# A change to a kernel

A Trainium2 kernel in Tile. Each change is traced through the code before it is run; then its result is given, and at the end why.

## The inputs

From the reference program:

~~~python
D_MODEL = 1024
BATCH = 1
SEQ = 1024
DEPTH = 1
DEC_BATCH = 1
DEC_SEQ = 1024
PAST_LEN = 128
ATT_HEADS = 8
HEAD_DIM = 64
ATT_WIDTH = ATT_HEADS * HEAD_DIM
SSM_WIDTH = D_MODEL - ATT_WIDTH
SSM_GROUP_CH = 16
SSM_GROUPS = SSM_WIDTH // SSM_GROUP_CH
SSM_STATE = 64
MIX_WIDTH = ATT_WIDTH + SSM_WIDTH
IN_COLS = 3 * ATT_WIDTH + SSM_WIDTH
D_FF = 4 * D_MODEL
PLE_DIM = 256
NUM_BUCKETS = 32
REL_MAX_DISTANCE = 1024
DIL_WINDOWS = (128, 512, 2048)
DIL_RATES = (1, 4, 16)
DT_MIN = 0.001
DT_MAX = 0.1
RMS_EPS = 1e-6
NEG_INF = -1e30
kernel_name = 'hybrid_s5_dilated_attention_encoder'
_first_inputs = setup_inputs
_narrow_inputs = setup_inputs
~~~

The reference program's inputs, by name, type and shape:

~~~text
x_prompt: float32 [1, 1024, 1024]
x_sample: float32 [1, 1024, 1024]
p_prompt: float32 [1, 1, 1024, 256]
p_sample: float32 [1, 1, 1024, 256]
rel_bias: float32 [32, 8]
g_mix: float32 [1, 1024]
w_in: float32 [1, 1024, 2048]
ssm_a_re: float32 [1, 2, 32, 64]
ssm_a_im: float32 [1, 2, 32, 64]
ssm_log_dt: float32 [1, 2, 32]
ssm_b_re: float32 [1, 2, 32, 64, 16]
ssm_b_im: float32 [1, 2, 32, 64, 16]
ssm_c_re: float32 [1, 2, 32, 16, 64]
ssm_c_im: float32 [1, 2, 32, 16, 64]
ssm_d: float32 [1, 32, 16]
w_glu: float32 [1, 512, 512]
b_glu: float32 [1, 512]
g_att_out: float32 [1, 512]
g_ssm_out: float32 [1, 512]
w_out: float32 [1, 1024, 1024]
g_mlp: float32 [1, 1024]
w_mlp1: float32 [1, 1024, 4096]
w_mlp2: float32 [1, 4096, 1024]
g_ple: float32 [1, 1024]
w_ple_gate: float32 [1, 1024, 1024]
w_ple_proj: float32 [1, 256, 1024]
g_final: float32 [1024]
~~~

## The kernel

This version passes the check below. Parts that the changes do not touch are left out, as marked.

~~~python
import math
from contextlib import ExitStack
import concourse.bass as bass
import concourse.tile as tile
from concourse import mybir
from concourse._compat import with_exitstack
from concourse.masks import make_identity
F32 = mybir.dt.float32
F32R = mybir.dt.float32r
BF16 = mybir.dt.bfloat16
I32 = mybir.dt.int32
AF = mybir.ActivationFunctionType
ALU = mybir.AluOpType
PSUM = bass.MemoryType.PSUM
P = 128
S = 1024
D = 1024
NG = 32
NCK = 128
# ... lines 20 to 47 left out
    W = NG
    def t(name, shape=None):
# ... lines 50 to 56 left out
    pst = ps.tile([P, 4, P], F32, tag="gp", name="p_ps")
# ... lines 58 to 70 left out
    sg = t("p_sg", [1])
# ... lines 72 to 125 left out
    for src, pv, pwt in ((pw_re, pv_re, pwt_re), (pw_im, pv_im, pwt_im)):
# ... lines 127 to 157 left out
class Ssm:
    def __init__(self, nc, tabs, pool, ps, pk, ident, b_re, b_im, c_re, c_im, d, mask16, u_scr, y_scr):
        self.nc, self.tabs, self.pool, self.ps, self.pk, self.ident = nc, tabs, pool, ps, pk, ident
        self.io = (b_re, b_im, c_re, c_im, d)
        self.mask16, self.u_scr, self.y_scr = mask16, u_scr, y_scr
        self.st = {}
    def t(self, name, shape, tag=None, bufs=1):
# ... lines 165 to 170 left out
        sh = [P, 4, 8, 16]
# ... lines 172 to 178 left out
        _, _, _, _, pwt_re, pwt_im, _, fre, fim = self.tabs
# ... lines 180 to 192 left out
        sh = [P, 4, 16, 8]
# ... lines 194 to 202 left out
        u, _, wt = self.st["in", b]
# ... lines 204 to 206 left out
            pw = self.ps.tile([P, 4, P], F32, tag="gp", name="s_pw")
# ... lines 208 to 219 left out
                pb = self.ps.tile([P, 2, 256], F32, tag="gp", name="s_pb")
# ... lines 221 to 234 left out
        for src, dst in ((t1, bre), (bim, t2)):
# ... lines 236 to 253 left out
        ps, ident = self.pk, self.ident
        _, _, c_re, c_im, d = self.io
        _, _, pv_re, pv_im, _, _, _, _, _ = self.tabs
# ... lines 257 to 271 left out
        sh = [P, 4, 10, 16]
# ... lines 273 to 320 left out
    def turn(self, x, name):
        o = self.t(name, [4, P])
        self.nc.scalar.copy(o.rearrange("p g (h s) -> p g s h", h=16), x)
        return o
# ... lines 325 to 328 left out
        _, bim, t1, _ = self.st["h", b]
# ... lines 330 to 333 left out
            py = self.ps.tile([P, 2, 256], F32, tag="gp", name="s_py")
# ... lines 335 to 342 left out
    def step(self, b):
        if b == 0:
            self.tables(0)
            self.inputs(0)
            self.outputs(0)
        self.head(b)
        self.back(b)
        self.shifts(b)
        if b < 7:
            self.inputs(b + 1)
            self.outputs(b + 1)
        self.tail(b)
        if b < 7:
            self.tables(b + 1)
def rstd_newton(nc, ss, n_feat, shape, tags, names):
    v = nc.vector
    a, r, q = (pl.tile([P] + shape, F32, tag=tag, name=names + x) for (pl, tag), x in zip(tags, "arq"))
    v.tensor_scalar(a, ss, 1.0 / n_feat, 1e-6, op0=ALU.mult, op1=ALU.add)
    v.tensor_scalar(r.bitcast(I32), a.bitcast(I32), -0.5, 1597463007.0, op0=ALU.mult, op1=ALU.add)
    for _ in range(3):
        if shape == [1]:
            v.scalar_tensor_tensor(q, r, a, r, op0=ALU.mult, op1=ALU.mult)
        else:
            v.tensor_tensor(q, r, r, op=ALU.mult)
            v.tensor_tensor(q, q, a, op=ALU.mult)
        v.tensor_scalar(q, q, -0.5, 1.5, op0=ALU.mult, op1=ALU.add)
        v.tensor_tensor(r, r, q, op=ALU.mult)
    return r
class Act:
    def __init__(self, pool, halves=(0, 1)):
        self.pool = pool
        self.hi, self.lo = {}, {}
        for th in halves:
            self.half(th)
    def half(self, th):
        for kq in range(2):
            for d, n in ((self.hi, "h"), (self.lo, "l")):
                d[kq, th] = self.pool.tile([P, 4, 512], F32R, tag="act", name=f"act{n}{kq}{th}")
# ... lines 381 to 385 left out
    def put(self, nc, kq, T, ps):
        c = slice(P * (T % 4), P * (T % 4) + P)
        hi, lo = self.hi[kq, T // 4][:, :, c], self.lo[kq, T // 4][:, :, c]
        nc.scalar.copy(hi, ps)
        return nc.vector.tensor_tensor(lo, ps, hi.bitcast(F32), op=ALU.subtract)
def mm3(nc, out, l, r, first, last):
    nc.tensor.matmul(out, l[0], r[0], start=first, stop=False)
    nc.tensor.matmul(out, l[1], r[0], start=False, stop=False)
    nc.tensor.matmul(out, l[0], r[1], start=False, stop=last)
class Weights:
    def __init__(self, nc, raw, pool, lo_eng):
        self.nc, self.raw, self.pool, self.lo_eng = nc, raw, pool, lo_eng
    def load(self, src, shape, eng=None):
        nc = self.nc
        eng = eng or self.lo_eng
        w = self.raw.tile([P] + shape, F32, tag="raw", name="wraw")
        hi = self.pool.tile([P] + shape, F32R, tag="wh", name="whi")
        lo = self.pool.tile([P] + shape, F32R, tag="wl", name="wlo")
        nc.sync.dma_start(out=w, in_=src)
        nc.scalar.copy(hi, w)
        eng.tensor_tensor(lo, w, hi.bitcast(F32), op=ALU.subtract)
        return hi, lo
    def cols(self, w, c0, nk=8, eng=None):
        return self.load(w[:, c0:c0 + P].rearrange("(k p) c -> p k c", p=P), [nk, P], eng)
    def rows(self, w, k0, c0, width=512):
        return self.load(w[P * k0:P * k0 + 2 * P, c0:c0 + width].rearrange("(k p) c -> p k c", p=P), [2, width])
def tok_rows(ap, T):
    return ap[P * T:P * T + P]
# ... lines 414 to 427 stand in the diff
    ma = pool.tile([8, NL], F32, name="ma")
    ln = pool.tile([8, NL], F32, name="ln")
    nc.sync.dma_start(out=oh, in_=onehot)
    nc.sync.dma_start(out=ma, in_=maskadd)
    nc.vector.memset(rb, 0.0)
    nc.sync.dma_start(out=rb[0:32, 0:8], in_=rel_bias)
    for i in range(2):
        c = slice(448 * i, 448 * i + 448)
        pl = ps.tile([P, 448], F32, tag="gp", name="b_ps")
        nc.tensor.matmul(pl, rb, oh[:, c], start=True, stop=True)
        nc.vector.tensor_tensor(ln[:, c], pl[0:8], ma[:, c], op=ALU.add)
    nc.sync.dma_start(out=lines, in_=ln)
def rstd_rows(nc, small, srcs, n, junks):
    m = len(srcs)
    ss = small.tile([P, m], F32, tag="ss", name="ss")
    for i, src in enumerate(srcs):
        nc.scalar.activation(junks[i], src, AF.Square, accum_out=ss[:, i:i + 1])
    return rstd_newton(nc, ss, n, [m], [(small, "na"), (small, "nr"), (small, "nq")], "n")
def norm_to_act(nc, small, ps, tag, ident, act, T0, srcs, dsts, gbc, nk=8, junks=None):
    r = rstd_rows(nc, small, srcs, nk * P, junks or dsts)
    last = None
    for t, (src, dst) in enumerate(zip(srcs, dsts)):
        nc.vector.scalar_tensor_tensor(dst, src, r[:, t:t + 1], gbc, op0=ALU.mult, op1=ALU.mult)
        for kq in range(nk // 4):
            pt = ps.tile([P, 4, P], F32, tag=tag, name="n_ps")
# ... lines 453 to 455 left out
            last = act.put(nc, kq, T0 + t, pt)
    return last
class PhaseA:
    def __init__(self, nc, tc, ctx, early, g_mix, w_in, ident, scr):
        self.nc, self.w_in, self.ident, self.scr = nc, w_in, ident, scr
        self.wraw = early
        def pool(name, bufs, **k):
            return ctx.enter_context(tc.tile_pool(name=name, bufs=bufs, reuse_waits="tile", **k))
        self.actp = pool("Aa", 8)
        self.wp = pool("Aw", 5)
        self.zp = pool("Az", 4)
        self.sm = pool("As", 4)
        self.pg = pool("Ag", 3, space=PSUM)
        self.pp = pool("Agp", 2, space=PSUM)
        self.gbc = early.tile([P, 2, 640], F32, tag="bt", name="gmix", bufs=1).rearrange("p a b -> p (a b)")[:, 0:D]
        self.g_mix = g_mix
        self.last = None
        self.W = Weights(nc, self.wraw, self.wp, nc.vector)
    def norm(self, x, xp, groups=(4, 4), loads={}):
# ... lines 475 to 477 left out
        for T in range(8):
# ... lines 479 to 485 left out
        T = 0
        for n in groups:
            junks = [xp.tile([P, D], BF16, tag="junk", name="junk", bufs=1) for _ in range(n)]
# ... lines 489 to 492 left out
    def moved(self, act, store):
        dr = self.scr["act"]
        tiles = [d[kq, th] for th in range(2) for d in (act.hi, act.lo) for kq in range(2)]
        for i, t in enumerate(tiles):
            t = t.bitcast(F32).rearrange("p k c -> p (k c)")
            if store:
                self.nc.sync.dma_start(out=dr[i], in_=t)
            else:
                self.nc.sync.dma_start(out=t, in_=dr[i])
        return act
# ... lines 503 to 509 left out
    def u(self, s, act, wbs):
        nc, scr = self.nc, self.scr
        for th in range(2):
            for f in range(4):
                o = self.fm(act, th, wbs[f])
                us = self.zp.tile([P, 8, 64], F32, tag="z", name="us")
                nc.scalar.copy(us, o.rearrange("p (c s) -> p s c", s=8))
                nc.sync.dma_start(out=scr["u"][8 * f:8 * f + 8, :, :, s, 64 * th:64 * th + 64]
                                  .rearrange("g h s c -> (g h) s c"), in_=us)
    def wqk(self, pp):
        return [(nm, i, 2 * pp + k, self.W.cols(self.w_in, 512 * i + P * (2 * pp + k)))
                for k in range(2) for i, nm in enumerate(("zq", "zk"))]
    def qk(self, s, act, between):
        nc, scr = self.nc, self.scr
        for pp in range(2):
            ws = self.wqk(pp)
            for th in range(2):
                between(2 * pp + th)
                c = slice(512 * th, 512 * th + 512)
                for nm, i, p, wb in ws:
                    o = self.fm(act, th, wb)
# ... lines 531 to 536 stand in the diff
        for T in range(8):
            if between and T == 4:
                between()
            o = self.pg.tile([P, 512], F32, tag="g", name="ag")
            for k in range(8):
                wb = wbs[k // 2]
                mm3(nc, o, act.lhs(k, T), (wb[0][:, k % 2], wb[1][:, k % 2]), k == 0, k == 7)
            z = self.zp.tile([P, 512], F32, tag="z", name="zv")
            nc.scalar.copy(z, o)
            dst = scr["zv", s]
            nc.sync.dma_start(out=dst[64 + P * T:64 + P * T + P], in_=z)
            if T == 0:
# ... lines 549 to 554 stand in the diff
        self.early = early
# ... lines 556 to 576 stand in the diff
                return ld.tile(shape, dt, tag=name, name=name)
            return self.early.tile(shape, dt, tag=tag, name=name, bufs=3 if tag == "raw" else 1)
        with self.tc.high_priority(offset=FIRST_AHEAD if n == 0 else LOAD_AHEAD):
# ... lines 580 to 776 stand in the diff
        self.ident, self.scr, self.g = ident, scr, g
        if load:
            nc.sync.dma_start(out=g, in_=io["g_att_out"].partition_broadcast(P))
    def put(self, nc, kq, T, ps):
        o = self.pool.tile([P, 4, P], F32, tag=self.tag, name="ato")
        nc.scalar.copy(o, ps)
        nc.sync.dma_start(out=self.scr["mixa", self.s][:, :, P * T:P * T + P].rearrange("f p c -> p f c"), in_=o)
    def run(self, s, T0, n):
        nc = self.nc
        self.s = s
        ats = []
        for t in range(n):
            at = self.pool.tile([P, 512], F32, tag=self.tag, name="att")
            nc.sync.dma_start(out=at, in_=self.scr["att", s][T0 + t])
# ... lines 791 to 796 stand in the diff
        self.b = {}
    def half(self, i):
        for j in range(2):
            self.b[i, j] = self.pool.tile([P, 4, 512], F32, tag="act", name=f"blk{i}{j}")
    def put(self, nc, kq, T, ps):
        return nc.scalar.copy(self.b[T // 4, kq][:, :, P * (T % 4):P * (T % 4) + P], ps)
class PhaseC:
    def __init__(self, nc, tc, ctx, bp, io, ident, scr):
        self.nc, self.tc, self.io, self.ident, self.scr = nc, tc, io, ident, scr
        self.bp = bp
        def pool(name, bufs, **k):
            return ctx.enter_context(tc.tile_pool(name="C" + name, bufs=bufs, reuse_waits="tile", **k))
        self.sp = pool("s", 2, side="right")
        self.ops = pool("o", 3, side="right")
# ... lines 811 to 814 left out
        self.gp = pool("g", 1)
        self.sm = pool("n", 4)
# ... lines 817 to 822 left out
    def norm(self, h, gb, a, i):
        a.half(i)
        fts = [self.sp.tile([P, D], F32, tag="s", name="ft") for _ in range(4)]
        junks = [self.gp.tile([P, D], BF16, tag="junk", name="junk") for _ in range(4)]
        norm_to_act(self.nc, self.sm, self.pm1, "m1", self.ident, a, 4 * i, h[4 * i:4 * i + 4], fts, gb, 8, junks)
    def split(self, pool, tag, src, shape, lo_eng):
        hi = pool.tile([P] + shape, F32R, tag=tag[0], name="hi")
        lo = pool.tile([P] + shape, F32R, tag=tag[1], name="lo")
        self.nc.scalar.copy(hi, src)
        lo_eng.tensor_tensor(lo, src, hi.bitcast(F32), op=ALU.subtract)
# ... lines 833 to 845 left out
    def strassen(self, A, s1, B, t2, read, end=(range(4),)):
# ... lines 847 to 868 left out
    def rows(nc, w, r0, pool, tag):
# ... lines 870 to 873 left out
    def first(cls, nc, bp, io, scr, s):
        A = {}
        for j, nm in enumerate(("mixa", "ssm")):
# ... lines 877 to 891 left out
        return self.bp.tile([P, 4, 512], F32, tag=tag, name="x_" + tag)
    def into_h(self, h, u2, new, last, half=None):
# ... lines 894 to 898 left out
        dst = {1: [(0, 0)], 2: [(0, 0)], 6: [], 5: [(0, 1), (4, 1)], 3: [(0, 1)], 7: [(4, 1), (4, 0)], 4: [(4, 0)]}
# ... lines 900 to 914 left out
    def run(self, s, x, p, y, first=None):
        nc, io, scr, ident = self.nc, self.io, self.scr, self.ident
        v = nc.vector
        pm1 = self.pm1
        A, B = first or self.first(nc, self.bp, io, scr, s)
# ... lines 920 to 922 left out
        for j, nm in enumerate(("mixa", "ssm")):
            A[1, j] = self.mixed(nc, self.actp, "act", scr, s, 1, nm)
        h = []
        for T in range(8):
# ... lines 927 to 935 left out
        for ch in range(8):
            hid = [self.bp.tile([P, 2, 2, 512], F32, tag=f"a{i}", name=f"hid{i}") for i in range(2)]
            def weights(blk):
                ws = []
                for kq in range(2):
                    w = self.raw.tile([P, 4, P], F32, tag="raw", name="w1")
                    nc.sync.dma_start(out=w, in_=io["w_mlp1"][512 * kq:512 * kq + 512, 512 * ch + P * blk:512 * ch + P * blk + P]
                                      .rearrange("(k p) c -> p k c", p=P))
                    ws.append(self.split(self.wp, ("w", "w"), w, [4, P], nc.gpsimd))
                return ws
# ... lines 946 to 1012 left out
            if s == 0 and ch < 7:
                if ch == 0:
                    N = AttNorm(nc, self.raw, "raw", self.sm, pm1, "m1", ident, self.gvec(io["g_att_out"], 512), io, scr)
# ... lines 1016 to 1021 left out
            junks = [self.gp.tile([P, D], BF16, tag="junk", name="junk") for _ in Ts]
# ... lines 1023 to 1026 left out
        def gated(i, T, l, pre):
# ... lines 1028 to 1030 left out
            for k in range(2):
                hi, lo = pa[T // 4, k]
                mm3(nc, o2, (hi[:, tc_], lo[:, tc_]), (wph[:, k, c], wpl[:, k, c]), k == 0, k == 1)
            sg = self.raw.tile([P, 512], F32, tag="raw", name="sg")
# ... lines 1035 to 1057 left out
def encoder_kernel(ctx, tc, io, y_prompt, y_sample):
    nc = tc.nc
    c = ctx.enter_context(tc.tile_pool(name="const", bufs=1))
    ident = c.tile([P, P], F32, name="ident")
    make_identity(nc, ident)
    ones = c.tile([P, P], F32, name="ones")
    nc.gpsimd.memset(ones, 1.0)
    m16 = c.tile([16, 16], F32, name="m16")
    scr = {"u": tc.dram_tile([NG, 16, 8, 2, NCK], F32, name="u_scr"),
           "y": tc.dram_tile([NG, 16, 8, 2, NCK], F32, name="y_scr"),
           "act": tc.dram_tile([8, P, 2048], F32, name="act_scr"),
           "lines": tc.dram_tile([8, NL], F32, name="lines")}
    for s in range(2):
        scr["zv", s] = tc.dram_tile([1152, 512], F32, name=f"zv{s}")
        scr["att", s] = tc.dram_tile([8, P, 512], F32, name=f"att{s}")
        scr["mixa", s] = tc.dram_tile([4, P, S], F32, name=f"mixa{s}")
        scr["ssm", s] = tc.dram_tile([4, P, S], F32, name=f"ssm{s}")
# ... lines 1075 to 1080 stand in the diff
        right = ExitStack()
        keep = right.enter_context(tc.tile_pool(name="keep", bufs=1, side="right"))
        early = ab.enter_context(tc.tile_pool(name="early", bufs=3, reuse_waits="tile"))
        with ExitStack() as as_:
            A = PhaseA(nc, tc, as_, early, io["g_mix"], io["w_in"], ident, scr)
            ps_gp = A.pp
            with tc.tile_pool(name="prep", bufs=1, side="right", reuse_waits="tile") as prep:
                with (tc.tile_pool(name="x", bufs=8, side="right", reuse_waits="tile") as xp,
                      tc.tile_pool(name="Ap", bufs=3, space=PSUM, reuse_waits="tile") as A.pt):
                    wbs = []
                    eng = nc.gpsimd
                    def gain():
                        nc.sync.dma_start(out=A.gbc, in_=io["g_mix"].partition_broadcast(P))
                    def more(*fs):
                        wbs.extend(A.wu(f, eng) for f in fs)
                    act = A.norm(xs[1], xp, STARTS, {1: gain, 4: lambda: more(0), 6: lambda: more(1), 8: lambda: more(2, 3)})
                    after = A.last
                    A.moved(act, True)
                    A.u(1, act, wbs)
                    act = A.norm(xs[0], xp)
                    A.u(0, act, [A.wu(f, eng) for f in range(4)])
                nc.sync.dma_start(out=m16, in_=io["m16"])
                hold = ab.enter_context(ExitStack())
                hold.enter_context(tc.issue_after(after.ins if hasattr(after, "ins") else after))
                tabs = ssm_params(nc, keep, prep, ps_gp, ident, io["ssm_a_re"], io["ssm_a_im"], io["ssm_log_dt"],
                                  *ssm_in, m16)
                bias_lines(nc, prep, ps_gp, io["rel_bias"], io["onehot"], io["maskadd"], scr["lines"])
                hold.close()
            ssmp = right.enter_context(tc.tile_pool(name="ssm", bufs=1, side="right", reuse_waits="tile"))
            pk = as_.enter_context(tc.tile_pool(name="Ak", bufs=3, space=PSUM, reuse_waits="tile"))
            M = Ssm(nc, tabs, ssmp, ps_gp, pk, ident, *ssm_in, m16, scr["u"], scr["y"])
            M.step(0)
            A.v(0, act, lambda: M.step(1))
            A.qk(0, act, lambda p: M.step(2 + p) if p < 3 else None)
            act = A.moved(Act(A.actp), False)
            A.qk(1, act, lambda p: M.step(5 + p) if p < 3 else None)
            A.v(1, act)
# ... lines 1118 to 1141 stand in the diff
            C.run(s, xs[s], ps_[s], ys[s], first if s == 0 else None)
_INS = ["x_prompt", "x_sample", "p_prompt", "p_sample", "rel_bias", "g_mix", "w_in", "ssm_a_re", "ssm_a_im",
        "ssm_log_dt", "ssm_b_re", "ssm_b_im", "ssm_c_re", "ssm_c_im", "ssm_d", "w_glu", "b_glu", "g_att_out",
        "g_ssm_out", "w_out", "g_mlp", "w_mlp1", "w_mlp2", "g_ple", "w_ple_gate", "w_ple_proj", "g_final"]
_STEPS = (1, 2, 3, 4, 5, 6, 7, 8, 15, 27, 50, 91, 166, 305, 559)
def _constants():
    import numpy as np
    def bucket(rel):
        return sum(abs(rel) >= t for t in _STEPS) + (16 if rel > 0 else 0)
    onehot = np.zeros((P, NL), np.float32)
    mask = np.full((NL,), NEG, np.float32)
# ... lines 1153 to 1164 left out
    return onehot, np.ascontiguousarray(np.broadcast_to(mask, (8, NL))), np.eye(16, dtype=np.float32)
# ... lines 1166 to 1173 left out
    arrays, io = {}, {}
# ... lines 1175 to 1179 left out
        elif name not in ("rel_bias", "g_final", "onehot", "maskadd", "m16"):
            ap = ap[0]
        io[name] = ap
# ... lines 1183 to 1187 left out
~~~

## The check

Each version is built for the chip and then run in the instruction-level simulator with its race detector on. The run must end, and the outputs must be finite and agree with the reference within bounds. A version can fail by a data race, a semaphore race, a deadlock, NaN or inf, wrong values, a read of memory that it has not written, or a refusal by the build. The simulator fills memory that was never written with NaN and refuses most reads of bytes that still belong to an earlier tile. Tile gives a tile its slot at its first write; tiles of one tag take their slots in the order in which the code first writes them, while other ready work may be reordered; a deadlock over slots is found when the kernel is built.

## Change 1, to the kernel above

~~~diff
--- before.py
+++ after.py
@@ -414,14 +414,10 @@
 NL = 896
 LOAD_AHEAD = 300
 FIRST_AHEAD = 2500
-FIRST_AT = 7
 STARTS = (2, 2, 4)
 U_DVE = (1, 3)
 U_AT = {6: [(0, 1)], 3: [(4, 1)], 7: [(4, 0)]}
-GLU_END = 4
-ATT_AT = 5
-JOIN_AT = 2
-GLU_AT = (1, 3)
+GLU_LATE = 6
 def bias_lines(nc, pool, ps, rel_bias, onehot, maskadd, lines):
     oh = pool.tile([P, NL], F32, name="oh")
     rb = pool.tile([P, P], F32, name="rb")
@@ -531,6 +527,9 @@
                     z = self.zp.tile([P, 512], F32, tag="z", name="z")
                     nc.scalar.activation(z, o, AF.Copy, scale=0.125 if i == 0 else 1.0)
                     nc.sync.dma_start(out=scr[nm, s, p][:, c], in_=z)
+                    zr = self.zp.tile([P, 4, P], F32, tag="z", name="zr")
+                    nc.scalar.activation(zr, o.rearrange("p (f r) -> p r f", r=4), AF.Copy, scale=0.125 if i == 0 else 1.0)
+                    nc.sync.dma_start(out=scr[nm + "r", s, p][:, :, P * th:P * th + P], in_=zr)
     def v(self, s, act, between=None):
         nc, scr = self.nc, self.scr
         wbs = [self.W.rows(self.w_in, 2 * i, 1024) for i in range(4)]
@@ -549,6 +548,7 @@
                 nc.sync.dma_start(out=dst[0:64], in_=z[0:64])
             if T == 7:
                 nc.sync.dma_start(out=dst[1088:1152], in_=z[64:128])
+WAITS = "waits"
 class PhaseB:
     def __init__(self, nc, tc, ctx, early, ident, scr):
         self.nc, self.tc, self.ident, self.scr = nc, tc, ident, scr
@@ -556,21 +556,39 @@
         def pool(name, bufs, **k):
             return ctx.enter_context(tc.tile_pool(name=name, bufs=bufs, reuse_waits="tile", **k))
         self.ld = [pool("Bl0", 1)]
-        self.sp = pool("Bs", 5)
+        self.sp = pool("Bs", 7)
         self.ptp = pool("Bpt", 4)
         self.op = pool("Bo", 2)
         self.ap = pool("Ba", 1)
         self.sm = pool("Bsm", 2)
-        self.np = pool("Bn", 5)
         self.ld.append(pool("Bl1", 1))
-        self.ps_s = pool("Bps", 3, space=PSUM)
+        self.ps_s = pool("Bps", 4, space=PSUM)
         self.ps_o = pool("Bpo", 1, space=PSUM)
-        self.ps_g = pool("Bpg", 1, space=PSUM)
         self.ps_t = pool("Bpt2", 2, space=PSUM)
         self.ps_x = pool("Bpx", 1, space=PSUM)
-        self.open = None
-    def load(self, s, p, n):
+        self.tasks, self.queue, self.busy, self.normed = [], [], False, False
+        self.pairs, self.pss, self.sbs, self.pts = {}, {}, {}, {}
+    def take(self, name, first=False, half=0):
+        me = object()
+        self.queue.insert(0 if first else len(self.queue), me)
+        while self.busy or self.queue[0] is not me or self.half not in (0, half):
+            yield WAITS
+        self.queue.pop(0)
+        return self.bank(name)
+    def bank(self, name):
+        self.busy = True
+        return self.ps_x.tile([P, 4, P], F32, tag="px", name=name)
+    def give(self):
+        self.busy = False
+    def between(self, half):
+        self.half = half
+        said = [(t, next(t, self)) for t in list(self.tasks)]
+        said = [(t, next(t, self) if x is WAITS and not self.busy else x) for t, x in said]
+        ended = [t for t, x in said if x is self]
+        self.tasks = [t for t in self.tasks if t not in ended]
+    def load(self, n):
         nc, scr = self.nc, self.scr
+        s, p = n // 4, n % 4
         ld = self.ld[n % 2]
         def first(shape, dt, tag, name):
             if n % 2:
@@ -580,197 +598,303 @@
             q, k = (first([P, S], F32, "raw", nm) for nm in "qk")
             for t, nm in ((q, "zq"), (k, "zk")):
                 nc.sync.dma_start(out=t, in_=scr[nm, s, p])
-            zv = scr["zv", s][:, P * p:P * p + P]
-            vc = ld.tile([P, 4, 2, P], F32, tag="vc", name="vc")
-            for r in range(4):
-                nc.sync.dma_start(out=vc[:, r], in_=zv[64:1088].rearrange("(f m r) e -> r m f e", m=P, r=4)[r])
-            v64 = ld.tile([P, 9, P], F32, tag="v64", name="v64")
-            nc.sync.dma_start(out=v64, in_=zv.rearrange("(j m) e -> m j e", m=P))
             bt = first([P, 2, 640], F32, "bt", "bt")
             lines = scr["lines"]
             for h in range(2):
                 o = lines.offset + (2 * p + h) * NL
                 nc.sync.dma_start(out=bt[:, h, 0:256], in_=bass.AP(lines.tensor, o + 513, [[1, P], [1, 256]]))
                 nc.sync.dma_start(out=bt[:, h, 256:640], in_=bass.AP(lines.tensor, o + 1, [[1, P], [1, 384]]))
-        return vc, v64, q, k, bt
-    def pair(self, s, p, n):
-        nc, ident = self.nc, self.ident
-        v = nc.vector
-        vc, v64, q, k, bt = self.load(s, p, n)
-        sta = self.sm.tile([P, 2, 2, 8], F32, tag="sta", name="sta")
-        stb = self.sm.tile([P, 4, 2, 2, 2], F32, tag="stb", name="stb")
-        ota = self.op.tile([P, S], F32, tag="ota", name="ota")
-        otb = self.op.tile([P, S], F32, tag="otb", name="otb")
-        for blk in range(8):
-            if blk == JOIN_AT and self.open:
-                self.join()
-            isA, b = blk < 4, blk % 4
-            po = self.ps_o.tile([P, 256], F32, tag="po", name="po")
-            pss = [self.ps_s.tile([P, 2, 256], F32, tag="ps", name="pss") for _ in range(2)]
-            sbs = [self.sp.tile([P, 2, 256], F32, tag="sb", name="sb") for _ in range(2)]
-            pts = []
-            def cols(u):
-                i = 2 * b + u
-                return slice(64 if isA and i == 0 else 0, 192 if isA and i == 7 else 256)
-            for u in range(2):
-                w = cols(u)
-                for h in range(2):
-                    r = slice(64 * h, 64 * h + 64)
-                    if isA:
-                        i = 2 * b + u
-                        ql = q[r, P * i:P * i + P]
-                        kr = k[r, P * i - 64 + w.start:P * i - 64 + w.stop]
-                    else:
-                        ql = q[r, 512 * u + b:512 * u + b + 509:4]
-                        kr = k[r, b:S:4]
-                    nc.tensor.matmul(pss[h][:, u, w], ql, kr, start=True, stop=True)
+            zv = scr["zv", s][:, P * p:P * p + P]
+            v64 = ld.tile([P, 9, P], F32, tag="v64", name="v64")
+            nc.sync.dma_start(out=v64, in_=zv.rearrange("(j m) e -> m j e", m=P))
+            qr, kr = (ld.tile([P, 4, 256], F32, tag=nm, name=nm) for nm in ("qr", "kr"))
+            for t, nm in ((qr, "zqr"), (kr, "zkr")):
+                nc.sync.dma_start(out=t, in_=scr[nm, s, p])
+            vc = ld.tile([P, 4, 2, P], F32, tag="vc", name="vc")
+            for r in range(4):
+                nc.sync.dma_start(out=vc[:, r], in_=zv[64:1088].rearrange("(f m r) e -> r m f e", m=P, r=4)[r])
+        d = self.pairs[n] = dict(q=q, k=k, qr=qr, kr=kr, vc=vc, v64=v64, bt=bt)
+        return d
+    def some(self, n, what):
+        d = self.pairs[n]
+        if what not in d:
+            assert n - 2 not in self.pairs
+            pool, shape = {"sta": (self.sm, [2, 2, 8]), "stb": (self.sm, [4, 2, 2, 2]), "ota": (self.op, [S]),
+                           "otb": (self.op, [S])}[what]
+            d[what] = pool.tile([P] + shape, F32, tag=what, name=what)
+        return d[what]
+    @staticmethod
+    def cols(blk, u):
+        return slice(64 if blk == u == 0 else 0, 192 if blk == 3 and u else 256)
+    def scores(self, g):
+        n, blk = g // 8, g % 8
+        if n not in self.pairs:
+            self.load(n)
+        d, b = self.pairs[n], blk % 4
+        self.pss[g] = pss = [self.ps_s.tile([P, 2, 256], F32, tag="ps", name="pss") for _ in range(2)]
+        for u in range(2):
+            w = self.cols(blk, u)
             for h in range(2):
-                sb = sbs[h]
-                for u in range(2):
-                    w = cols(u)
-                    if isA:
-                        i = 2 * b + u
-                        bias = bt[:, h, 0:256][:, ::-1][:, w]
-                        nm, dn = sta[:, 0, h, i:i + 1], sta[:, 1, h, i:i + 1]
-                    else:
-                        bias = bt[:, h, 256 + P * u:512 + P * u][:, ::-1]
-                        nm, dn = stb[:, b, 0, h, u:u + 1], stb[:, b, 1, h, u:u + 1]
-                    if w.start:
-                        nc.gpsimd.memset(sb[:, u, 0:w.start], 0.0)
-                    if w.stop < 256:
-                        nc.gpsimd.memset(sb[:, u, w.stop:256], 0.0)
-                    v.tensor_tensor_reduce(out=sb[:, u, w], in0=pss[h][:, u, w], in1=bias, op0=ALU.add, op1=ALU.min,
-                                           scale=-1.0, scalar=1e30, accum_out=nm)
-                    nc.scalar.activation(sb[:, u, w], sb[:, u, w], AF.Exp, bias=nm, scale=-1.0, accum_out=dn)
-                pt = self.ps_t.tile([P, 4, P], F32, tag="pt", name="pt")
-                for u in range(2):
-                    for kt in range(2):
-                        slot = 2 * u + kt if isA else 2 * kt + u
-                        nc.tensor.transpose(pt[:, slot], sb[:, u, P * kt:P * kt + P], ident)
-                pT = self.ptp.tile([P, 4, P], F32, tag="pT", name="pT")
-                (v.tensor_copy if h else nc.scalar.copy)(pT, pt)
-                pts.append(pT)
-            if isA:
-                seq = [(v64[:, 2 * b + 1], slice(1, 3), slice(0, 256)), (v64[:, 2 * b], slice(0, 1), slice(0, 128)),
-                       (v64[:, 2 * b + 2], slice(3, 4), slice(128, 256))]
+                r = slice(64 * h, 64 * h + 64)
+                if blk < 4:
+                    i = 2 * b + u
+                    ql = d["q"][r, P * i:P * i + P]
+                    kr = d["k"][r, P * i - 64 + w.start:P * i - 64 + w.stop]
+                else:
+                    ql = d["qr"][r, b, P * u:P * u + P]
+                    kr = d["kr"][r, b]
+                self.nc.tensor.matmul(pss[h][:, u, w], ql, kr, start=True, stop=True)
+    def stats(self, g, h, u):
+        n, blk = g // 8, g % 8
+        if blk < 4:
+            st, i = self.some(n, "sta"), 2 * blk + u
+            return [st[:, j, h, i:i + 1] for j in range(2)]
+        st = self.some(n, "stb")
+        return [st[:, blk - 4, j, h, u:u + 1] for j in range(2)]
+    def reduced(self, g, h):
+        nc, blk = self.nc, g % 8
+        bt = self.pairs[g // 8]["bt"]
+        self.sbs[g, h] = sb = self.sp.tile([P, 2, 256], F32, tag="sb", name="sb")
+        for u in range(2):
+            w = self.cols(blk, u)
+            if blk < 4:
+                bias = bt[:, h, 0:256][:, ::-1][:, w]
             else:
-                seq = [(vc[:, b, kt], slice(2 * kt, 2 * kt + 2), slice(0, 256)) for kt in range(2)]
-            for m_, (vv, sl, oc) in enumerate(seq):
-                for h in range(2):
-                    r = slice(64 * h, 64 * h + 64)
-                    nc.tensor.matmul(po[r, oc], vv[:, r], pts[h][:, sl].rearrange("p a c -> p (a c)"),
-                                     start=m_ == 0, stop=m_ == len(seq) - 1)
-            if isA:
-                nc.scalar.copy(ota[:, 256 * b:256 * b + 256], po)
-            else:
-                nc.scalar.copy(otb[:, b:S:4], po)
-        sx = self.sm.tile([P, 4, 2, 2, 2], F32, tag="sx", name="sx")
+                bias = bt[:, h, 256 + P * u:512 + P * u][:, ::-1]
+            if w.start:
+                nc.vector.memset(sb[:, u, 0:w.start], 0.0)
+            if w.stop < 256:
+                nc.vector.memset(sb[:, u, w.stop:256], 0.0)
+            nc.vector.tensor_tensor_reduce(out=sb[:, u, w], in0=self.pss[g][h][:, u, w], in1=bias, op0=ALU.add, op1=ALU.min,
+                                           scale=-1.0, scalar=1e30, accum_out=self.stats(g, h, u)[0])
+    def exponent(self, g, h):
+        sb = self.sbs[g, h]
+        for u in range(2):
+            w = self.cols(g % 8, u)
+            nm, dn = self.stats(g, h, u)
+            self.nc.scalar.activation(sb[:, u, w], sb[:, u, w], AF.Exp, bias=nm, scale=-1.0, accum_out=dn)
+    def turn(self, g, h):
+        sb = self.sbs.pop((g, h))
+        self.pts[g, h] = pt = self.ps_t.tile([P, 4, P], F32, tag="pt", name="pt")
+        for u in range(2):
+            for kt in range(2):
+                slot = 2 * u + kt if g % 8 < 4 else 2 * kt + u
+                self.nc.tensor.transpose(pt[:, slot], sb[:, u, P * kt:P * kt + P], self.ident)
+    def fetch(self, g, h):
+        pT = self.ptp.tile([P, 4, P], F32, tag="pT", name="pT")
+        (self.nc.vector.tensor_copy if h else self.nc.scalar.copy)(pT, self.pts[g, h])
+        self.pts[g, h] = pT
+    def values(self, g):
+        n, blk = g // 8, g % 8
+        d, b = self.pairs[n], blk % 4
+        po = self.ps_o.tile([P, 256], F32, tag="po", name="po")
+        if blk < 4:
+            seq = [(d["v64"][:, 2 * b + 1], slice(1, 3), slice(0, 256)), (d["v64"][:, 2 * b], slice(0, 1), slice(0, 128)),
+                   (d["v64"][:, 2 * b + 2], slice(3, 4), slice(128, 256))]
+        else:
+            seq = [(d["vc"][:, b, kt], slice(2 * kt, 2 * kt + 2), slice(0, 256)) for kt in range(2)]
+        pts = [self.pts.pop((g, h)) for h in range(2)]
+        for m_, (vv, sl, oc) in enumerate(seq):
+            for h in range(2):
+                r = slice(64 * h, 64 * h + 64)
+                self.nc.tensor.matmul(po[r, oc], vv[:, r], pts[h][:, sl].rearrange("p a c -> p (a c)"),
+                                      start=m_ == 0, stop=m_ == len(seq) - 1)
+        self.po = po
+    def put(self, g):
+        n, blk = g // 8, g % 8
+        b = blk % 4
+        if blk < 4:
+            self.nc.scalar.copy(self.some(n, "ota")[:, 256 * b:256 * b + 256], self.po)
+        else:
+            self.nc.scalar.copy(self.some(n, "otb")[:, b:S:4], self.po)
+    def step(self, g, N=64):
+        def on(x):
+            return 0 <= x < N
+        if on(g - 1):
+            self.values(g - 1)
+        if on(g):
+            self.turn(g, 0)
+        if on(g + 2):
+            self.reduced(g + 2, 0)
+        if on(g + 1):
+            self.exponent(g + 1, 0)
+        if on(g):
+            self.fetch(g, 0)
+        if on(g - 1):
+            self.put(g - 1)
+        self.between(0)
+        if on(g):
+            self.turn(g, 1)
+        if on(g + 3):
+            self.scores(g + 3)
+        if on(g):
+            self.fetch(g, 1)
+        if on(g + 2):
+            self.reduced(g + 2, 1)
+        if on(g + 1):
+            self.exponent(g + 1, 1)
+        if on(g + 1) and (g + 1) % 8 == 7:
+            self.moved((g + 1) // 8)
+        if on(g - 1) and (g - 1) % 8 == 7 and g < N:
+            self.tasks.insert(0, self.joined((g - 1) // 8))
+        self.between(1)
+    def moved(self, n):
+        nc = self.nc
+        d = self.pairs[n]
+        d["sx"] = sx = self.sm.tile([P, 4, 2, 2, 2], F32, tag="sx", name="sx")
         for j in range(4):
             nc.gpsimd.dma_start(out=sx[:, j].rearrange("p k h f -> p (k h f)"),
-                                in_=stb[32 * j:32 * j + 32].rearrange("p r k h f -> p r (k h f)"))
-        self.open = (s, p, n, sta, sx, ota, otb)
-    def join(self):
-        nc, scr, ident = self.nc, self.scr, self.ident
+                                in_=d["stb"][32 * j:32 * j + 32].rearrange("p r k h f -> p r (k h f)"))
+    def weights(self, n):
+        nc = self.nc
         v = nc.vector
-        s, p, n, sta, sx, ota, otb = self.open
-        self.open = None
+        sta, sx = self.pairs[n]["sta"], self.pairs[n]["sx"]
         def tk(x):
             return x.rearrange("p h (f j) -> p j h f", j=4)
-        m = self.sm.tile([P, 2, 8], F32, tag="m", name="m")
-        ea = self.sm.tile([P, 2, 8], F32, tag="ea", name="ea")
-        eb = self.sm.tile([P, 2, 8], F32, tag="eb", name="eb")
-        dn = self.sm.tile([P, 2, 8], F32, tag="dn", name="dn")
+        m, ea, eb, dn = (self.sm.tile([P, 2, 8], F32, tag=nm, name=nm) for nm in ("m", "ea", "eb", "dn"))
         v.tensor_tensor(tk(m), tk(sta[:, 0]), sx[:, :, 0], op=ALU.min)
         v.tensor_tensor(ea, m, sta[:, 0], op=ALU.subtract)
         v.tensor_tensor(tk(eb), tk(m), sx[:, :, 0], op=ALU.subtract)
+        yield
         nc.scalar.activation(ea, ea, AF.Exp)
         nc.scalar.activation(eb, eb, AF.Exp)
+        yield
         v.tensor_tensor(dn, ea, sta[:, 1], op=ALU.mult)
         v.tensor_tensor(tk(m), tk(eb), sx[:, :, 1], op=ALU.mult)
         v.tensor_tensor(dn, dn, m, op=ALU.add)
         v.reciprocal(dn, dn)
         v.tensor_tensor(ea, ea, dn, op=ALU.mult)
         v.tensor_tensor(eb, eb, dn, op=ALU.mult)
+        return ea, eb
+    def joined(self, n, last=False):
+        nc, scr, ident = self.nc, self.scr, self.ident
+        v = nc.vector
+        for _ in range(0 if last else 2):
+            yield
+        ea, eb = yield from self.weights(n)
+        if not last:
+            yield
         at = self.ap.tile([P, 8, 2, 64], F32, tag="at", name="at")
         tb = self.ap.tile([P, 4, 2, 64], F32, tag="tb", name="tb")
+        d = self.pairs.pop(n)
         for tq in range(2):
-            for src, w, dst in ((ota, ea, at[:, 4 * tq:4 * tq + 4]), (otb, eb, tb)):
-                if n == 7 and src is otb:
+            for src, w, dst in ((d["ota"], ea, at[:, 4 * tq:4 * tq + 4]), (d["otb"], eb, tb)):
+                if last:
                     px = self.ps_s.tile([P, 4, P], F32, tag="ps", name="px")
-                elif n == 7 and tq == 1:
-                    px = self.ps_o.tile([P, 4, P], F32, tag="po", name="px")
                 else:
-                    px = self.ps_x.tile([P, 4, P], F32, tag="px", name="px")
+                    px = yield from self.take("px", True)
                 for i in range(4):
                     T = 4 * tq + i
                     nc.tensor.transpose(px[:, i], src[:, P * T:P * T + P], ident)
+                if not last:
+                    yield
                 ww = w[:, :, 4 * tq:4 * tq + 4].rearrange("p h t -> p t h").unsqueeze(3).to_broadcast([P, 4, 2, 64])
                 v.tensor_tensor(dst, px.rearrange("p t (h e) -> p t h e", h=2), ww, op=ALU.mult)
-            (v if n == 7 else nc.gpsimd).tensor_tensor(at[:, 4 * tq:4 * tq + 4], at[:, 4 * tq:4 * tq + 4], tb, op=ALU.add)
+                if not last:
+                    self.give()
+            (v if last else nc.gpsimd).tensor_tensor(at[:, 4 * tq:4 * tq + 4], at[:, 4 * tq:4 * tq + 4], tb, op=ALU.add)
+        s, p = n // 4, n % 4
         nc.sync.dma_start(out=scr["att", s][:, :, P * p:P * p + P].rearrange("t p e -> p t e"),
                           in_=at.rearrange("p t h e -> p t (h e)"))
+        self.done = n
 class Glu:
-    def __init__(self, nc, tc, ctx, io, ident, ones, scr, ps):
-        self.nc, self.io, self.ident, self.ones, self.scr, self.ps = nc, io, ident, ones, scr, ps
+    def __init__(self, nc, tc, ctx, io, ident, ones, scr, B):
+        self.nc, self.io, self.ident, self.ones, self.scr, self.B = nc, io, ident, ones, scr, B
         def pool(name, bufs, **k):
             return ctx.enter_context(tc.tile_pool(name=name, bufs=bufs, reuse_waits="tile", side="right", **k))
         self.one = pool("G1", 1)
         self.two = pool("G2", 2)
-        self.W = Weights(nc, self.two, self.two, nc.gpsimd)
         self.cols = self.one.tile([P, 8], F32, name="cols")
         nc.sync.dma_start(out=self.cols[:, 0:4], in_=io["b_glu"].rearrange("(f p) -> p f", p=P))
         nc.sync.dma_start(out=self.cols[:, 4:8], in_=io["g_ssm_out"].rearrange("(f p) -> p f", p=P))
+        self.w = self.one.tile([P, 4, 512], F32, name="wglu")
+        nc.sync.dma_start(out=self.w, in_=io["w_glu"].rearrange("(k p) c -> p k c", p=P))
+        self.gt, self.halves = {}, 0
+        B.tasks += [self.gelu(), self.unit(0)]
+    def gelu(self):
+        nc, scr = self.nc, self.scr
+        C0 = math.sqrt(2.0 / math.pi)
+        for _ in range(GLU_LATE):
+            yield
         nc.vector.tensor_scalar(self.cols, self.cols, 0.5, None, op0=ALU.mult)
-    def run(self, s):
-        nc, io, scr, cols = self.nc, self.io, self.scr, self.cols
+        for s in range(2):
+            self.gt[s] = []
+            for f in range(4):
+                yt = self.two.tile([P, 8, NCK], F32, tag="yt", name="yt")
+                nc.sync.dma_start(out=yt, in_=scr["y"][8 * f:8 * f + 8, :, :, s].rearrange("g h t c -> (g h) t c"))
+                g_ = self.two.tile([P, S], F32, tag=f"g{f}", name=f"g{f}")
+                z = yt.rearrange("p s c -> p (s c)")
+                e = self.two.tile([P, S], F32, tag="ge", name="ge")
+                nc.gpsimd.tensor_tensor(e, z, z, op=ALU.mult)
+                for _ in range(3):
+                    yield
+                nc.vector.scalar_tensor_tensor(e, e, 1 / (4 * 0.044715), z, op0=ALU.add, op1=ALU.mult)
+                yield
+                nc.scalar.activation(e, e, AF.Tanh, scale=8 * 0.044715 * C0)
+                yield
+                nc.vector.scalar_tensor_tensor(g_.rearrange("p (c s) -> p s c", s=8), e.rearrange("p (s c) -> p s c", s=8), 1.0,
+                                               yt, op0=ALU.add, op1=ALU.mult)
+                self.gt[s].append(g_)
+    def unit(self, s):
+        nc, B, cols = self.nc, self.B, self.cols
         v = nc.vector
-        gt = []
-        C0 = math.sqrt(2.0 / math.pi)
-        for f in range(4):
-            yt = self.two.tile([P, 8, NCK], F32, tag="yt", name="yt")
-            nc.sync.dma_start(out=yt, in_=scr["y"][8 * f:8 * f + 8, :, :, s].rearrange("g h t c -> (g h) t c"))
-            g_ = self.one.tile([P, S], F32, tag=f"g{f}", name=f"g{f}")
-            z = yt.rearrange("p s c -> p (s c)")
-            e = self.one.tile([P, S], F32, tag="ge", name="ge")
-            nc.gpsimd.tensor_tensor(e, z, z, op=ALU.mult)
-            nc.gpsimd.tensor_scalar(e, e, 8 * 0.044715 * C0, 2 * C0, op0=ALU.mult, op1=ALU.add)
-            nc.gpsimd.tensor_tensor(e, e, z, op=ALU.mult)
-            nc.scalar.activation(e, e, AF.Tanh)
-            v.scalar_tensor_tensor(g_.rearrange("p (c s) -> p s c", s=8), e.rearrange("p (s c) -> p s c", s=8), 1.0, yt,
-                                   op0=ALU.add, op1=ALU.mult)
-            gt.append(g_)
+        while len(self.gt.get(s, [])) < 4:
+            yield
+        gt = self.gt[s]
+        yield
         for th in range(2):
             c = slice(512 * th, 512 * th + 512)
-            hi = self.one.tile([P, 4, 512], F32R, tag="ghi", name="ghi")
-            lo = self.one.tile([P, 4, 512], F32R, tag="glo", name="glo")
+            while self.halves + 2 <= 2 * s + th:
+                yield
+            sq = self.one.tile([P, 4, 512], F32, tag="sq", name="sq")
+            go = [self.two.tile([P, 512], F32, tag=f"o{f}", name=f"o{f}") for f in range(4)]
             for f in range(4):
-                nc.gpsimd.tensor_copy(hi[:, f], gt[f][:, c])
-                nc.gpsimd.tensor_tensor(lo[:, f], gt[f][:, c], hi[:, f].bitcast(F32), op=ALU.subtract)
-            for f in range(4):
-                wb = self.W.cols(io["w_glu"], P * f, 4)
-                o = self.ps.tile([P, 512], F32, tag="gp", name="glu")
+                while B.half == 0 or B.busy:
+                    yield B.half and WAITS
+                o = B.bank("glu")
+                o = o.rearrange("p a b -> p (a b)")
                 for k in range(4):
-                    mm3(nc, o, (wb[0][:, k], wb[1][:, k]), (hi[:, k], lo[:, k]), k == 0, k == 3)
+                    nc.tensor.matmul(o, self.w[:, k, P * f:P * f + P], gt[k][:, c], start=k == 0, stop=k == 3)
+                yield
                 sg = self.two.tile([P, 512], F32, tag="sg", name="sg")
                 nc.scalar.activation(sg, o, AF.Tanh, bias=cols[:, f:f + 1], scale=0.5)
-                v.scalar_tensor_tensor(gt[f][:, c], sg, 1.0, gt[f][:, c], op0=ALU.add, op1=ALU.mult)
-            sq = self.one.tile([P, 4, 512], F32, tag="ghi", name="sq")
-            for f in range(4):
-                nc.gpsimd.tensor_tensor(sq[:, f], gt[f][:, c], gt[f][:, c], op=ALU.mult)
-            nc.gpsimd.tensor_tensor(sq[:, 0:2], sq[:, 0:2], sq[:, 2:4], op=ALU.add)
-            o = self.ps.tile([P, 512], F32, tag="gp", name="ssq")
-            for t in range(4):
-                for f in range(2):
-                    nc.tensor.matmul(o[:, t:t + 1], sq[:, f, P * t:P * t + P], self.ones[:, 0:1], start=f == 0, stop=f == 1)
-            r = rstd_newton(nc, o[:, 0:4], 2048, [4], [(self.one, "ra"), (self.one, "rr"), (self.one, "rq")], "g")
-            dg = self.two.tile([P, 4, P], F32, tag="sg", name="dg")
-            sh = [P, 4, P]
-            v.tensor_tensor(dg, self.ident.unsqueeze(1).to_broadcast(sh), r.unsqueeze(2).to_broadcast(sh), op=ALU.mult)
-            r = self.ps.tile([P, 512], F32, tag="gp", name="rows")
-            nc.tensor.matmul(r, self.ones, dg.rearrange("p t c -> p (t c)"), start=True, stop=True)
-            for f in range(4):
-                v.scalar_tensor_tensor(gt[f][:, c], gt[f][:, c], cols[:, 4 + f:5 + f], r, op0=ALU.mult, op1=ALU.mult)
-                nc.sync.dma_start(out=scr["ssm", s][f, :, c], in_=gt[f][:, c])
+                B.give()
+                yield
+                v.scalar_tensor_tensor(go[f], sg, 1.0, gt[f][:, c], op0=ALU.add, op1=ALU.mult)
+                nc.gpsimd.tensor_tensor(sq[:, f], go[f], go[f], op=ALU.mult)
+            B.tasks.append(self.norm(s, th, go, sq))
+        if s == 0:
+            B.tasks.append(self.unit(1))
+    def norm(self, s, th, go, sq):
+        nc, B = self.nc, self.B
+        v = nc.vector
+        nc.gpsimd.tensor_tensor(sq[:, 0:2], sq[:, 0:2], sq[:, 2:4], op=ALU.add)
+        for _ in range(4):
+            yield
+        o = yield from B.take("ssq")
+        o = o.rearrange("p a b -> p (a b)")
+        for t in range(4):
+            for f in range(2):
+                nc.tensor.matmul(o[:, t:t + 1], sq[:, f, P * t:P * t + P], self.ones[:, 0:1], start=f == 0, stop=f == 1)
+        yield
+        yield
+        r = rstd_newton(nc, o[:, 0:4], 2048, [4], [(self.one, "ra"), (self.one, "rr"), (self.one, "rq")], "g")
+        B.give()
+        dg = self.two.tile([P, 4, P], F32, tag="sg", name="dg")
+        sh = [P, 4, P]
+        v.tensor_tensor(dg, self.ident.unsqueeze(1).to_broadcast(sh), r.unsqueeze(2).to_broadcast(sh), op=ALU.mult)
+        yield
+        yield
+        r = yield from B.take("rows")
+        r = r.rearrange("p a b -> p (a b)")
+        nc.tensor.matmul(r, self.ones, dg.rearrange("p t c -> p (t c)"), start=True, stop=True)
+        for f in range(4):
+            if f % 2 == 0:
+                yield
+            v.scalar_tensor_tensor(go[f], go[f], self.cols[:, 4 + f:5 + f], r, op0=ALU.mult, op1=ALU.mult)
+            nc.sync.dma_start(out=self.scr["ssm", s][f, :, 512 * th:512 * th + 512], in_=go[f])
+        B.give()
+        self.halves += 1
 class AttNorm:
     def __init__(self, nc, pool, tag, small, ps, ptag, ident, g, io, scr, load=False):
         self.nc, self.pool, self.tag, self.small, self.ps, self.ptag = nc, pool, tag, small, ps, ptag
@@ -791,6 +915,36 @@
             ats.append(at)
         junk = self.pool.tile([P, 512], F32, tag=self.tag, name="junk")
         norm_to_act(nc, self.small, self.ps, self.ptag, self.ident, self, T0, ats, ats, self.g, 4, [junk] * n)
+def att_norm(nc, B, pool, g, io, scr, s):
+    nc.sync.dma_start(out=g, in_=io["g_att_out"].partition_broadcast(P))
+    ats = [pool.tile([P, 512], F32, tag="an", name="att") for _ in range(8)]
+    for T, at in enumerate(ats):
+        nc.sync.dma_start(out=at, in_=scr["att", s][T])
+    for _ in range(4):
+        yield
+    junk = pool.tile([P, 512], BF16, tag="junk", name="junk", bufs=1)
+    ss = B.sm.tile([P, 8], F32, tag="ss", name="ss")
+    for T, at in enumerate(ats):
+        nc.scalar.activation(junk, at, AF.Square, accum_out=ss[:, T:T + 1])
+        if T % 2:
+            yield
+    r = rstd_newton(nc, ss, 512, [8], [(B.sm, "na"), (B.sm, "nr"), (B.sm, "nq")], "n")
+    yield
+    px = None
+    for T, at in enumerate(ats + [None]):
+        if at is not None:
+            nc.vector.scalar_tensor_tensor(at, at, r[:, T:T + 1], g, op0=ALU.mult, op1=ALU.mult)
+        yield
+        if px is not None:
+            o = pool.tile([P, 4, P], F32, tag="ao", name="ato", bufs=2)
+            nc.scalar.copy(o, px)
+            B.give()
+            nc.sync.dma_start(out=scr["mixa", s][:, :, P * T - P:P * T].rearrange("f p c -> p f c"), in_=o)
+        if at is not None:
+            px = yield from B.take("n_ps", half=1)
+            for i in range(4):
+                nc.tensor.transpose(px[:, i], at[:, P * i:P * i + P], B.ident)
+    B.normed = True
 class Blocks:
     def __init__(self, pool):
         self.pool = pool
@@ -1075,6 +1229,7 @@
         for p in range(4):
             for nm in ("zq", "zk"):
                 scr[nm, s, p] = tc.dram_tile([P, S], F32, name=f"{nm}{s}{p}")
+                scr[nm + "r", s, p] = tc.dram_tile([P, 4, 256], F32, name=f"{nm}r{s}{p}")
     xs, ps_, ys = (io["x_prompt"], io["x_sample"]), (io["p_prompt"], io["p_sample"]), (y_prompt, y_sample)
     ssm_in = [io[n] for n in ("ssm_b_re", "ssm_b_im", "ssm_c_re", "ssm_c_im", "ssm_d")]
     with ExitStack() as ab:
@@ -1118,24 +1273,24 @@
         right.close()
         with ExitStack() as bs:
             B = PhaseB(nc, tc, bs, early, ident, scr)
-            with ExitStack() as gs:
-                G = Glu(nc, tc, gs, io, ident, ones, scr, B.ps_g)
-                for n in range(GLU_END):
-                    B.pair(n // 4, n % 4, n)
-                    if n in GLU_AT:
-                        G.run(GLU_AT.index(n))
-            bp = ctx.enter_context(tc.tile_pool(name="Cb", bufs=1, reuse_waits="tile", side="right"))
-            for n in range(GLU_END, 8):
-                if n == FIRST_AT:
+            bs.enter_context(tc.manual_schedule(engines={mybir.EngineType.PE, mybir.EngineType.Activation, mybir.EngineType.DVE}))
+            gs = ExitStack()
+            G = Glu(nc, tc, gs, io, ident, ones, scr, B)
+            bp = first = None
+            for g in range(-3, 65):
+                B.step(g)
+                if bp is None and G.halves == 4 and g >= 40:
+                    gs.close()
+                    bp = ctx.enter_context(tc.tile_pool(name="Cb", bufs=1, reuse_waits="tile", side="right"))
+                    np_ = bs.enter_context(tc.tile_pool(name="Bn", bufs=8, reuse_waits="tile"))
+                    gatt = np_.tile([P, 512], F32, tag="gatt", name="gatt", bufs=1)
+                    B.tasks.append(att_norm(nc, B, np_, gatt, io, scr, 0))
+                if bp is not None and first is None and B.normed:
                     first = PhaseC.first(nc, bp, io, scr, 0)
-                if n == ATT_AT:
-                    np_ = B.np
-                    gatt = np_.tile([P, 512], F32, tag="gatt", name="gatt", bufs=1)
-                    N = AttNorm(nc, np_, "an", B.sm, B.ps_x, "px", ident, gatt, io, scr, True)
-                    for T in range(0, 8, 2):
-                        N.run(0, T, 2)
-                B.pair(n // 4, n % 4, n)
-            B.join()
+            while B.tasks:
+                B.between(0)
+            for _ in B.joined(7, True):
+                pass
     with ExitStack() as cs:
         C = PhaseC(nc, tc, cs, bp, io, ident, scr)
         for s in range(2):
~~~

### Trace

1. The hunks, in order.
 - Constants: the schedule constants go and `GLU_LATE = 6` comes.
 - `qk`: a second copy `zr` of `o` into the `z` tag (4 slots, still 2 KiB), stored to `zqr`/`zkr`.
 - `PhaseB`: `Bs` 5→7, `Bps` 3→4, `Bpg` and `Bn` gone; a task list shares the one `px` bank. `pair` is cut into `scores`, `reduced`, `exponent`, `turn`, `fetch`, `values`, `put`, ordered by `step`. `join` becomes the generator `joined`.
 - `Glu`: generators `gelu`, `unit`, `norm`; plain fp32 matmuls; new tags `sq`, `o0..3`, `wglu`.
 - `att_norm` is new. The kernel adds DRAM tiles `zqr`/`zkr` and a `manual_schedule` on PE, Activation and DVE.

2. Strided copy. `o.rearrange("p (f r) -> p r f", r=4)` gives zr[p,r,f] = o[p,4f+r], and the store goes to columns `P*th:P*th+P`. So `qr[:, b, m]` = q[4m+b]. The old operand `q[r, 512*u+b : ... : 4]` is m from 128u to 128u+127, which equals `d["qr"][r, b, P*u:P*u+P]`. `kr[r, b]` is k[b::4], 256 columns. Both halves th are stored before any load, under the names loaded (`nm + "r"`). ScalarE may read PSUM. Closed.

3. PSUM. `Bps` 4 + `Bpo` 1 + `Bpt2` 2 + `Bpx` 1 = 8 banks, the Trainium skill's count per partition. The K=64 matmuls for h=0 and h=1 use different row tiles but write different `pss` tiles, so they meet the skill's warning about row tiles in one bank. In `values`, `po[r]` separates partitions 0–63 from 64–127, so the start flags act on different quadrants. Closed.

4. Pipeline slots under fixed engine order. Step -3: `scores(0)`. Step -2: `reduced(0,0)`, `scores(1)`, `reduced(0,1)`. Step -1: `scores(2)` needs two `ps` slots; both tiles of g=0 had their last read written in step -2. In the middle, step g: `scores(g+3)` takes the slots of g+1, reduced in step g-1. `sb`: at most about five live of 7. `pt`: turned and fetched within a step. `po`: `put(g-1)` stands before the next `values`. No wait points at a later instruction. Last: step 64 runs `values(63)` and `put(63)`.

5. Does `assert n - 2 not in self.pairs` hold? For n=2, `sta` is first asked for at step 14. `joined(0)` enters at step 8 before `between(1)`; five plain yields put the pop in its sixth call, step 11 half 0. Later n shift by 8. `otb` and `ota` of n are first written at steps 8n+5 and 8n+1, while `joined(n-2)` should finish its transposes near step 8n-2. That depends on the bank queue, followed next.

6. The bank. `joined` takes only in half 0 and gives in half 1; it is queued at the front. `unit` takes in half 1 and gives in half 0. When `joined` runs first and sees `busy`, it yields `WAITS`; `unit` gives in the same pass, and the second pass of `between` lets `joined` take. So `joined(0)` takes at steps 11, 12, 13, 14, as needed. `norm` cannot overtake it because of `self.queue[0] is not me`; when `norm` ends `rows` in half 0, the second pass again admits `joined`. In step 51 `att_norm` gives in the same way. Closed by `if x is WAITS and not self.busy`.

7. Does Glu finish? `gelu` starts on call 7, five calls per f: set 0 is complete on call 27 (step 10 half 0), set 1 on call 47 (step 20 half 0).
 - `unit(0)` banks f0 at 10h1, one f per step; `norm` 0 appended at 14h1, `ssq` at 17h0, `rows` after `joined(1)` at 23h0, ended 24h0, halves=1.
 - `norm` 1: `ssq` 24h0, `rows` 26h0, halves=2 at 27h0.
 - `unit(1)` begins f0 at 25h1; `norm` 2 ends at 40h0; `norm` 3: `ssq` 40h0, `rows` 42h0, ended 43h0, halves=4.
 `bp` therefore opens after step 43, with all Glu generators ended before `gs.close()`. Nothing is left needing half 1 in the final `B.between(0)` loop.

8. Slots in Glu. `sq` has one slot and `unit` writes the next `sq` (15h1) before the `ssq` matmuls of the previous one (17h0). Can this lock? The writer is GpSimd, outside the manual set; the PE matmul needs only the earlier `sq` and its add, traced 15h0. GpSimd's `gelu` product for f2 is at 15h0 and for f3 at 17h1, so even in code order nothing needed before 17h0 stands behind it. `dg` shares tag `sg` (2 slots): written 18h0, read 23h0, with one `sg` (19h0) between, which fits the second slot; for `norm` 2, 34h0 and 39h0, again one. `go` has two sets, kept by `self.halves + 2 <= 2 * s + th`. Closed.

9. Values in Glu. (z² + 1/(4·0.044715))·z, scaled by 8·0.044715·C0, is the old tanh argument. `go` replaces the in-place update, so later f still multiply the unmodified `gt`; the old code had taken hi/lo beforehand. `cols` is halved on call 7, before first use at step 11. Each `ssq` column starts and ends before the next begins, so a `start` clearing the bank's bits harms no open sum.

10. `att_norm`. It begins at 44h0; `joined(3)` stored its columns at 38h1, so all four column blocks of `att` for s=0 have writers. Tile T's copy runs at index T+1 with `P * T - P`, and the `None` entry stores the eighth. It ends near 56h1; then `first` reads `mixa` and `ssm`, both written. `first` starts as None and `run` handles that anyway.

11. Old slots. `load(n)` runs at step 8n-3; the last `values` of n-2 is at step 8(n-2)+8. `raw` has three slots; the second of n=2 waits on pair 0's scores, long traced. `joined(7, True)` uses four `ps` tiles when no scores remain. `moved(7)` is at step 62 after `exponent(63, 1)`. Closed.

12. Space with Glu open. Left: `early` 17408, `Bl0` 16896, `Bl1` 30208, `Bs` 14336, `Bpt` 8192, `Bo` 16384, `Ba` 6144, small and const about 2.6 KiB: about 112,200. Glu: about 86,100. About 198,300 bytes against about 212,800, so it fits. After `gs.close()`, `Bn` adds 23,552; the size of `Cb` is in left-out lines, so that sum cannot be formed.

13. Forecast. No fault follows from the printed lines. The riskiest access is the shared `px` bank under fixed engine order; every `give()` is written after the bank's last reader, and the second pass in `between` keeps `joined` on time. What remains is the unseen `Cb` total and the slot behaviour under `manual_schedule`. A pass is expected.

Verdict before the run: it passes the check (chance of passing: 77 in 100).

### Result

The version passed the check. It also gave the right result on a Trainium2 chip.

## Why change 1 passed

A near version produced NaN or inf:

~~~text
NonfiniteError: mixa0_74 has 262144 nan elements, 100%
~~~

From that version to this one (the hunks that bear on the fault; 10 others are left out):

~~~diff
--- before.py
+++ after.py
@@ -566,15 +567,24 @@
         self.ps_t = pool("Bpt2", 2, space=PSUM)
         self.ps_x = pool("Bpx", 1, space=PSUM)
-        self.tasks, self.busy = [], False
+        self.tasks, self.queue, self.busy, self.normed = [], [], False, False
         self.pairs, self.pss, self.sbs, self.pts = {}, {}, {}, {}
-    def take(self, name, shape=(4, P)):
-        while self.busy:
-            yield
+    def take(self, name, first=False, half=0):
+        me = object()
+        self.queue.insert(0 if first else len(self.queue), me)
+        while self.busy or self.queue[0] is not me or self.half not in (0, half):
+            yield WAITS
+        self.queue.pop(0)
+        return self.bank(name)
+    def bank(self, name):
         self.busy = True
-        return self.ps_x.tile([P] + list(shape), F32, tag="px", name=name)
+        return self.ps_x.tile([P, 4, P], F32, tag="px", name=name)
     def give(self):
         self.busy = False
-    def between(self):
-        self.tasks = [t for t in self.tasks if next(t, self) is not self]
+    def between(self, half):
+        self.half = half
+        said = [(t, next(t, self)) for t in list(self.tasks)]
+        said = [(t, next(t, self) if x is WAITS and not self.busy else x) for t, x in said]
+        ended = [t for t, x in said if x is self]
+        self.tasks = [t for t in self.tasks if t not in ended]
     def load(self, n):
         nc, scr = self.nc, self.scr
@@ -914,31 +918,32 @@
 def att_norm(nc, B, pool, g, io, scr, s):
     nc.sync.dma_start(out=g, in_=io["g_att_out"].partition_broadcast(P))
-    for T0 in range(0, 8, 4):
-        ats = [pool.tile([P, 512], F32, tag="an", name="att") for _ in range(4)]
-        for t, at in enumerate(ats):
-            nc.sync.dma_start(out=at, in_=scr["att", s][T0 + t])
-        for _ in range(4):
+    ats = [pool.tile([P, 512], F32, tag="an", name="att") for _ in range(8)]
+    for T, at in enumerate(ats):
+        nc.sync.dma_start(out=at, in_=scr["att", s][T])
+    for _ in range(4):
+        yield
+    junk = pool.tile([P, 512], BF16, tag="junk", name="junk", bufs=1)
+    ss = B.sm.tile([P, 8], F32, tag="ss", name="ss")
+    for T, at in enumerate(ats):
+        nc.scalar.activation(junk, at, AF.Square, accum_out=ss[:, T:T + 1])
+        if T % 2:
             yield
-        junk = pool.tile([P, 512], BF16, tag="junk", name="junk", bufs=1)
-        ss = B.sm.tile([P, 4], F32, tag="ss", name="ss")
-        for t, at in enumerate(ats):
-            nc.scalar.activation(junk, at, AF.Square, accum_out=ss[:, t:t + 1])
-            if t == 1:
-                yield
+    r = rstd_newton(nc, ss, 512, [8], [(B.sm, "na"), (B.sm, "nr"), (B.sm, "nq")], "n")
+    yield
+    px = None
+    for T, at in enumerate(ats + [None]):
+        if at is not None:
+            nc.vector.scalar_tensor_tensor(at, at, r[:, T:T + 1], g, op0=ALU.mult, op1=ALU.mult)
         yield
-        r = rstd_newton(nc, ss, 512, [4], [(B.sm, "na"), (B.sm, "nr"), (B.sm, "nq")], "n")
-        yield
-        for t, at in enumerate(ats):
-            nc.vector.scalar_tensor_tensor(at, at, r[:, t:t + 1], g, op0=ALU.mult, op1=ALU.mult)
-            yield
-            px = yield from B.take("n_ps")
-            for i in range(4):
-                nc.tensor.transpose(px[:, i], at[:, P * i:P * i + P], B.ident)
-            yield
+        if px is not None:
             o = pool.tile([P, 4, P], F32, tag="ao", name="ato", bufs=2)
             nc.scalar.copy(o, px)
             B.give()
-            T = T0 + t
-            nc.sync.dma_start(out=scr["mixa", s][:, :, P * T:P * T + P].rearrange("f p c -> p f c"), in_=o)
+            nc.sync.dma_start(out=scr["mixa", s][:, :, P * T - P:P * T].rearrange("f p c -> p f c"), in_=o)
+        if at is not None:
+            px = yield from B.take("n_ps", half=1)
+            for i in range(4):
+                nc.tensor.transpose(px[:, i], at[:, P * i:P * i + P], B.ident)
+    B.normed = True
 class Blocks:
     def __init__(self, pool):
@@ -1275,15 +1280,14 @@
             for g in range(-3, 65):
                 B.step(g)
-                if bp is None and not G.left and g >= 40:
+                if bp is None and G.halves == 4 and g >= 40:
                     gs.close()
                     bp = ctx.enter_context(tc.tile_pool(name="Cb", bufs=1, reuse_waits="tile", side="right"))
-                    np_ = bs.enter_context(tc.tile_pool(name="Bn", bufs=6, reuse_waits="tile"))
+                    np_ = bs.enter_context(tc.tile_pool(name="Bn", bufs=8, reuse_waits="tile"))
                     gatt = np_.tile([P, 512], F32, tag="gatt", name="gatt", bufs=1)
                     B.tasks.append(att_norm(nc, B, np_, gatt, io, scr, 0))
-                if bp is not None and first is None and g >= 52:
+                if bp is not None and first is None and B.normed:
                     first = PhaseC.first(nc, bp, io, scr, 0)
-            print("left at the end of the steps:", len(B.tasks), "GLU", G.left)
             while B.tasks:
-                B.between()
+                B.between(0)
             for _ in B.joined(7, True):
                 pass
~~~

The place most likely to break is the order between `att_norm`, which stores `scr["mixa", 0]`, and `PhaseC.first`, which reads it. Both are issued from the same Python loop, so a read written too early has no earlier write to wait for. The printed line that keeps it right is `if bp is not None and first is None and B.normed`, since `B.normed = True` is set only after the eighth store.

The near version used a fixed step, `g >= 52`. Its message names `mixa0_74` with 262144 NaN elements, 100%. The DRAM tile holds 4·128·1024 = 524288 elements, so 262144 is one half of it, 4·128·512. None of that half had been written, while the simulator fills unwritten memory with NaN. Likely `G.left` reached zero so late that `att_norm` had stored nothing, or had barely been appended, when `first` was written; the exact near schedule is not run here.

The deciding rule, a read must be issued after its writes, comes from the code's order and the message. The half that `first` reads stands in left-out lines. In the passing version the hand count puts the last store at step 56 half 1, after `joined(5)` holds the bank in steps 51 to 54.

The trace in hindsight. Step 10 decided it: all eight tiles stored by 56h1, then `first`. It gives the order but never quotes `B.normed`, the guard that a near version lacked; step 13 instead ranks the shared `px` bank highest. Recounting confirms step 7's trips (set 0 on call 27, `halves=4` at 43h0), step 5's pop at 11h0, step 8's `dg` slots, and step 12's bytes. Step 10's claim about what `first` reads rests partly on left-out lines. The result settles the doubts of step 13 about the `Cb` total and `manual_schedule` slots for this build.

To carry over. When work is cut into generators advanced by a loop, check that a consumer of a DRAM scratch tile is issued after the producer's last store: on a flag set after that store, or at a loop index counted to lie behind it.
